# A change to a kernel

A Trainium2 kernel in Tile. Each change is traced through the code before it is run; then its result is given, and at the end why.

## The inputs

From the reference program:

~~~python
D_MODEL = 1024
BATCH = 1
SEQ = 512
DEPTH = 2
GRID_W = 64
CTX_LEN = 256
N_MIXERS = 3
Q_BLOCK = 128
ROPE_THETA = 10000.0
NORM_EPS = 1e-6
N_MOD = 6
MLA_HEADS = 8
MLA_Q_LORA = 512
MLA_KV_LORA = 256
MLA_NOPE = 128
MLA_ROPE = 64
MLA_V = 128
CONV_WIDTH = 3
CONV_DIM = D_MODEL
GQA_HEADS = 16
GQA_KV_HEADS = 8
GQA_HEAD_DIM = 128
MOE_GROUPS = 4
MOE_EXPERTS_PER_GROUP = 8
MOE_EXPERTS = MOE_GROUPS * MOE_EXPERTS_PER_GROUP
MOE_TOP_K = 2
MOE_FF = 512
MOE_BLOCK = 128
kernel_name = "hybrid_mla_conv_gqa_hier_moe_dit"
~~~

The reference program's inputs, by name, type and shape:

~~~text
x: float32 [1, 512, 1024]
c: float32 [1, 1024]
ctx: float32 [1, 256, 1024]
c_ctx: float32 [1024]
w_mod: float32 [2, 1024, 6144]
b_mod: float32 [2, 6144]
norm_mix_g: float32 [2, 1024]
norm_ffn_g: float32 [2, 1024]
mla_w_dq: float32 [1, 1024, 512]
mla_g_q: float32 [1, 512]
mla_w_uq: float32 [1, 512, 1536]
mla_w_dkv: float32 [1, 1024, 320]
mla_g_kv: float32 [1, 256]
mla_w_ukv: float32 [1, 256, 2048]
mla_w_o: float32 [1, 1024, 1024]
conv_w_in: float32 [1, 1024, 3072]
conv_w: float32 [1, 3, 1024]
conv_w_out: float32 [1, 1024, 1024]
gqa_w_qkv: float32 [0, 1024, 4096]
gqa_q_norm_g: float32 [0, 128]
gqa_k_norm_g: float32 [0, 128]
gqa_w_o: float32 [0, 2048, 1024]
moe_w_group: float32 [2, 1024, 4]
moe_b_group: float32 [2, 4]
moe_w_expert: float32 [2, 1024, 32]
moe_b_expert: float32 [2, 32]
moe_w_gate: float32 [2, 32, 1024, 512]
moe_w_up: float32 [2, 32, 1024, 512]
moe_w_down: float32 [2, 32, 512, 1024]
final_norm_g: float32 [1024]
~~~

## The kernel

This version passes the check below. Parts that the changes do not touch are left out, as marked.

~~~python
from contextlib import ExitStack
import numpy as np
import concourse.bass as bass
import concourse.tile as tile
from concourse import mybir
from concourse._compat import with_exitstack
F32 = mybir.dt.float32
F32R = mybir.dt.float32r
BF16 = mybir.dt.bfloat16
I32 = mybir.dt.int32
AF = mybir.ActivationFunctionType
ALU = mybir.AluOpType
AX = mybir.AxisListType.X
PSUM = bass.MemoryType.PSUM
P = 128
D = 1024
SEQ = 512
CTX = 256
NKEY = CTX + SEQ
DEPTH = 2
GRID_W = 64
HEADS = 8
ROPE = 64
NOPE = 128
QL = 512
KVL = 256
EXPERTS = 32
GROUPS = 4
PER = 8
FF = 512
SLOTS = 64
# ... lines 32 to 34 left out
NTAB = 5
C_ID = 0
# ... lines 37 to 49 left out
def _constants():
# ... lines 51 to 67 left out
    for r in range(P):
        a, lo, i = (r % ROPE) // 32, (r % 32) < half, r % half
# ... lines 70 to 74 left out
def backbone(ctx: ExitStack, tc: tile.TileContext, A, out):
    nc = tc.nc
    sync, act, dve, pool, pe = nc.sync, nc.scalar, nc.vector, nc.gpsimd, nc.tensor
    keep = ctx.enter_context(tc.tile_pool(name="keep", bufs=1))
# ... lines 79 to 87 left out
    def split(hi, lo, src, lo_engine=dve):
# ... lines 89 to 112 left out
    ident = kc[:, C_ID:C_ID + P]
    iota = kc[:, C_IOTA:C_IOTA + SEQ]
    i8 = kc[:, C_I8:C_I8 + PER]
    ones = keep.tile([P, P], F32, name="ones")
    dve.memset(ones, 1.0)
    ones_b = keep.tile([P, P], BF16, name="ones_b")
    dve.memset(ones_b, 1.0)
    tri_b = keep.tile([P, P], BF16, name="tri_b")
    bcol = keep.tile([P, DEPTH, 6, 8], F32, name="bcol")
    gcol = keep.tile([P, 2, DEPTH, 8], F32, name="gcol")
    mcol = keep.tile([P, DEPTH, 6, 2, 8], F32, name="mcol")
    R = keep.tile([P, 4, EXPERTS, NTAB], BF16, name="R")
    posm = keep.tile([P, 4, EXPERTS], F32, name="posm")
    novi = keep.tile([1, EXPERTS], I32, name="novi")
    def mod_load(l, g, j):
        wt = wblk(f"wm{l}{g}{j}")
# ... lines 129 to 136 left out
        tps = psum.tile([P, 4, P], F32, tag="s1", name=f"mtp{l}{g}")
# ... lines 138 to 151 left out
    def mod_steps(psum, l, g):
# ... lines 153 to 155 left out
        def step(js):
            mps = psum.tile([P, 512], F32, tag="s1", name=f"mps{l}{g}{js[0]}")
            for j in js:
                mod_product(mps, mv[j], j, j == js[0], j == js[-1])
            m = mps.rearrange("k (p q) -> k p q", q=4)
            if js[0] == 0:
# ... lines 162 to 164 left out
            if js[-1] == 7:
                mod_finish(psum, l, g)
        return load, step
    def diag_rows(diag, col):
        dve.tensor_mul(diag.rearrange("k (p j) -> k p j", j=8),
                       ident.unsqueeze(2).to_broadcast([P, P, 8]),
                       col.unsqueeze(1).to_broadcast([P, P, 8]))
    def rstd_of(sp, ss, n, dim, name):
        v = sp.tile([P, n], F32, tag=f"rv{n}", bufs=2, name=name + "v")
        dve.tensor_scalar(v, ss, 1.0 / dim, EPS, op0=ALU.mult, op1=ALU.add)
        s = sp.tile([P, n], F32, tag=f"rs{n}", bufs=2, name=name + "s")
        act.activation(s, v, AF.Sqrt)
        r = sp.tile([P, n], F32, tag=f"rr{n}", bufs=4, name=name + "r")
        dve.reciprocal(r, s)
# ... lines 179 to 181 left out
        dve.tensor_scalar(t, t, -0.5, 1.5, op0=ALU.mult, op1=ALU.add)
        dve.tensor_mul(r, r, t)
        return r
    def sq_sum(dst, src, width, junk):
        act.activation(junk[:, :width], src, AF.Square, accum_out=dst)
    def transposed(tp, src):
        v = src.rearrange("t (p j) -> t j p", j=8)
        for j in range(8):
            pe.transpose(tp[:, j, :], v[:, j, :], ident)
    gates = {(l, e, i): None for l in range(DEPTH) for e in range(EXPERTS) for i in range(4)}
    downs = {}
    def load_gates(l, n, blk):
        e, h, w = n // 4, n % 4 // 2, ("moe_w_gate", "moe_w_up")[n % 2]
        if e < EXPERTS:
            b = blk(f"gu{l}_{n}", F32).rearrange("p (j f) -> p j f", j=4)
            sync.dma_start(b, A[w][l, e].rearrange("(p j) f -> p j f", j=8)[:, 4 * h:4 * h + 4, :])
            gates[l, e, n % 4] = b
    def load_down(l, e):
        if e < EXPERTS:
            downs[l, e] = []
            for h in range(2):
                b = wblk(f"d{l}_{e}_{h}").rearrange("p (q f) -> p q f", q=2)
                sync.dma_start(b, A["moe_w_down"][l, e][256 * h:256 * h + 256].rearrange("(q p) f -> p q f", q=2))
                downs[l, e].append(b)
    def wo_half(w, nm, dh, rawblk, blk):
        wv = w.rearrange("(k p) f -> p k f", p=P)
        raws, hi, lo, steps = [], [], [], []
        def load():
            for kh in range(2):
                raw = rawblk(f"wo{nm}{dh}{kh}")
                sync.dma_start(raw.rearrange("p (k f) -> p k f", k=4),
                               wv[:, 4 * kh:4 * kh + 4, dh * 512:(dh + 1) * 512])
                raws.append(raw)
        def make(kh, k):
            if k == 0:
                hi.append(blk(f"woh{nm}{dh}{kh}", F32R))
                lo.append(blk(f"wol{nm}{dh}{kh}", F32R))
            s = slice(k * 512, (k + 1) * 512)
            split(hi[kh][:, s], lo[kh][:, s], raws[kh][:, s], pool if k % 2 else dve)
        for kh in range(2):
# ... lines 222 to 228 stand in the diff
        gps = psum.tile([P, D], F32, tag="s2", name=f"g1ps{l}")
        for h in range(2):
            pe.matmul(gps[:, h * 512:(h + 1) * 512], ones, diag[:, h * 512:(h + 1) * 512], start=True, stop=True)
        act.copy(g1, gps)
        opt = big(f"opt{l}").rearrange("p (b f) -> p b f", b=4)
        n = 0
        for dh in range(2):
            wh, wl = halves[dh]
            for t in range(4):
                ps = psum.tile([P, 512], F32, tag="s1", name=f"op{l}{dh}{t}")
                for k in range(8):
# ... lines 240 to 245 stand in the diff
                xs = x[t][:, dh * 512:(dh + 1) * 512]
# ... lines 247 to 265 stand in the diff
            xn = hold["xn"][:, t % 2]
            ss = sp.tile([P, 1], F32, tag="ss1", bufs=4, name=f"fs{l}{t}")
# ... lines 268 to 291 stand in the diff
            def new(*shape):
                n = int(np.prod(shape))
                v = tb[:, at[0]:at[0] + n]
                at[0] += n
                if len(shape) == 2:
                    v = v.rearrange("p (a b) -> p a b", b=shape[1])
# ... lines 298 to 395 stand in the diff
            tA, tB = ozblk(f"mA{l}", F32), ozblk(f"mB{l}", F32)
            xTs = [tA[:, i * 1024:(i + 1) * 1024].rearrange("p (j s) -> p j s", j=8) for i in range(2)]
            yst = mp.tile([P, 2, 512], F32R, name=f"yst{l}")
            ohs = mp.tile([P, 512], F32R, name=f"ohs{l}")
            sl, hT = tB[:, :256], tB[:, 256:512]
            g2 = tB[:, 512:1024]
            xTo = tB[:, 1024:1536].rearrange("p (j s) -> p j s", s=SLOTS)
            ys = tB[:, 1536:2048]
            tab = mp.tile([P, EXPERTS + 1, 2], F32, name=f"tab{l}")
            tabh = mp.tile([P, EXPERTS, 2], F32, name=f"tabh{l}")
            sel = mp.tile([P, 2], F32, name=f"sel{l}")
            NB = 2
            def wgt(name, dt):
                return ozblk(name, dt) if int(name.split("_")[1]) % 11 > 8 else big(name, dt)
            def onehot(pos, first, nb, tag):
                pt = mp.tile([P, 4, nb, SLOTS], BF16, tag=f"pt{nb}", bufs=nb, name=f"pt{l}_{tag}")
                dve.tensor_tensor(pt, pos.unsqueeze(3).to_broadcast([P, 4, nb, SLOTS]),
                                  iota[:, first:first + SLOTS].unsqueeze(1).unsqueeze(1).to_broadcast([P, 4, nb, SLOTS]),
                                  op=ALU.is_equal)
                return pt
            def table(pt, r, nb, c0, tag):
                tb = psum.tile([P, nb, NTAB], F32, tag="xt", name=f"tb{l}_{tag}")
                for i in range(nb):
                    for t in range(4):
                        for h in range(2):
                            pe.matmul(tb[64 * h:64 * h + 64, i, :], pt[:, t, i, :], r[:, t, i, :],
                                      start=t == 0, stop=t == 3, tile_position=(0, 64 * h))
                cc = slice(c0, c0 + nb)
# ... lines 424 to 431 stand in the diff
                            pe.matmul(xt[:, j - js[0], :], part(t, w)[:, j, :], pt[:, t].rearrange("p i s -> p (i s)"),
                                      start=j == js[0] and t == 0 and w == 0, stop=j == js[-1] and t == 3 and w == 2)
                def out_():
                    for j in js:
                        act.activation(dst[:, j, :], xt[:, j - js[0], :], AF.Identity,
                                       bias=mcol[:, l, 3, 0, j:j + 1], scale=mcol[:, l, 4, 0, j:j + 1])
                if not evac:
                    return out_
                out_()
            def gate_up(xT, e, n, gu, between):
                c = FF * n // P
                for j in range(8):
                    for s in range(2):
                        w = gates[l, e, j // 4 * 2 + s]
                        for h in range(P // n):
                            pe.matmul(gu[n * h:n * h + n, s, :], xT[:, j, :n], w[:, j % 4, c * h:c * h + c],
                                      start=j == 0 and s == 0, stop=j == 7 and s == 1, tile_position=(0, n * h))
                    if j in between:
                        between[j]()
                act.activation(sl[:, :c], gu[:, 0, :], AF.Silu)
                dve.tensor_mul(sl[:, :c], sl[:, :c], gu[:, 1, :])
            def h_T(n, tag):
                c = FF * n // P
                tp = psum.tile([P, 256], F32, tag="ht", name=f"htp{l}_{tag}")[:, :c]
                for q in range(c // P):
                    pe.transpose(tp[:, q * P:(q + 1) * P], sl[:, q * P:(q + 1) * P], ident)
                act.copy(hT[:, :c], tp)
            def down(e, n, y):
                d = downs[l, e]
                for i in range(2):
                    for k in ((i, i + 2) if n == SLOTS else (i,)):
                        for h in range(2):
                            for u in (range(1) if n == SLOTS else range(2)):
                                at = 64 * h + n * u
                                s = k % 2 * P + k // 2 * 64 if n == SLOTS else n * (2 * u + k)
                                r = k // 2 if n == SLOTS else u
                                pe.matmul(y[at:at + n, :], hT[:, s:s + n], d[r][:, k % 2, 512 * h:512 * h + 512],
                                          start=k == 0, stop=k == (3 if n == SLOTS else 1), tile_position=(0, at))
            def weighted(y, tw, eng):
                dve.scalar_tensor_tensor(ys, y, tw[:, 1:2], g2, op0=ALU.mult, op1=ALU.mult)
                y0, y1 = yst[:, 0], yst[:, 1]
                act.copy(y0[:64], ys[:64])
                act.copy(y1[64:], ys[64:])
                dve.tensor_scalar(ohs, iota, tw[:, 0:1], None, op0=ALU.is_equal)
                eng.tensor_sub(y0[64:], ys[:64], y0[:64].bitcast(F32))
                eng.tensor_sub(y1[:64], ys[64:], y1[64:].bitcast(F32))
            def combine(ns, tag):
                for n in ns:
                    t, h = n // 2, n % 2
                    cps = psum.tile([P, 512], F32, tag="c", bufs=3, name=f"c{l}_{tag}_{n}")
# ... lines 482 to 484 left out
            def block(e, pos, first, tag):
                pt = onehot(pos, first, 1, tag)
                xr = psum.tile([P, 512], F32, tag="xt", name=f"xr{l}_{tag}")
                for t in range(4):
                    for w in range(3):
                        for h in range(2):
                            pe.matmul(xr[64 * h:64 * h + 64, :], pt[:, t, 0, :], part(t, w)[:, 4 * h:4 * h + 4, :],
                                      start=t == 0 and w == 0, stop=t == 3 and w == 2, tile_position=(0, 64 * h))
                act.copy(ys, xr)
                table(pt, R[:, :, e:e + 1, :], 1, EXPERTS, tag)
# ... lines 495 to 497 left out
                for j in range(4):
                    for h in range(2):
                        k = 4 * h + j
                        act.activation(xTo[:, k, :], tx[:, j, h], AF.Identity,
                                       bias=mcol[:, l, 3, 0, k:k + 1], scale=mcol[:, l, 4, 0, k:k + 1])
                slo, hTo = ys[:, :256], ys[:, 256:]
                for q in range(2):
                    c = slice(q * P, (q + 1) * P)
                    gu = psum.tile([P, 2, P], F32, tag="o" if q == 0 else "c", bufs=1 if q == 0 else 3, name=f"gu{l}_{tag}{q}")
                    for j in range(8):
                        j = 4 * (j % 2) + j // 2
                        for s in range(2):
                            for h in range(2):
                                pe.matmul(gu[64 * h:64 * h + 64, s], xTo[:, j, :],
                                          gates[l, e, j // 4 * 2 + s][:, j % 4, 256 * h + q * P:256 * h + (q + 1) * P],
                                          start=j == 0 and s == 0, stop=j == 7 and s == 1, tile_position=(0, 64 * h))
                    act.activation(slo[:, c], gu[:, 0], AF.Silu)
                    dve.tensor_mul(slo[:, c], slo[:, c], gu[:, 1])
                y = psum.tile([P, 512], F32, tag="ht", name=f"y{l}_{tag}")
                dve.tensor_scalar(ohs, iota, tab[:, EXPERTS, 0:1], None, op0=ALU.is_equal)
                for q in range(2):
                    c = slice(q * P, (q + 1) * P)
                    tp = psum.tile([P, P], F32, tag="xt", name=f"htp{l}_{tag}{q}")
                    pe.transpose(tp, slo[:, c], ident)
                    act.copy(hTo[:, c], tp)
                    for k in (q, q + 2):
                        for h in range(2):
                            pe.matmul(y[64 * h:64 * h + 64, :], hTo[:, q * P + k // 2 * 64:q * P + k // 2 * 64 + 64],
                                      downs[l, e][k // 2][:, k % 2, 512 * h:512 * h + 512],
                                      start=k == 0, stop=k == 3, tile_position=(0, 64 * h))
                y0, y1 = yst[:, 0], yst[:, 1]
                cs = [slice(q * 256, (q + 1) * 256) for q in range(2)]
                for c in cs:
                    dve.scalar_tensor_tensor(ys[:, c], y[:, c], tab[:, EXPERTS, 1:2], g2[:, c], op0=ALU.mult, op1=ALU.mult)
                    act.copy(y0[:64, c], ys[:64, c])
                    act.copy(y1[64:, c], ys[64:, c])
                for c in cs:
                    dve.tensor_sub(y0[64:, c], ys[:64, c], y0[:64, c].bitcast(F32))
                    dve.tensor_sub(y1[:64, c], ys[64:, c], y1[64:, c].bitcast(F32))
                for q, c in enumerate(cs):
                    for t in range(4):
                        cps = psum.tile([P, 2, 256], F32, tag="c", bufs=3, name=f"c{l}_{tag}_{t}{q}")
# ... lines 540 to 543 left out
            def overflow(e, nv):
                with tc.If(nv > 1):
                    block(e, posm[:, :, e:e + 1], SLOTS, f"o{e}")
                    with tc.If(nv > 2):
                        block(e, posm[:, :, e:e + 1], 2 * SLOTS, f"p{e}")
                        with tc.If(nv > 3):
                            po = mp.tile([P, 4, 1], F32, tag="po", name=f"po{l}_{e}")
                            dve.tensor_scalar_add(po, posm[:, :, e:e + 1], -float(2 * SLOTS))
                            with tc.For_i(3, nv, 1):
                                dve.tensor_scalar_add(po, po, -float(SLOTS))
                                block(e, po, 0, f"q{e}")
            pts = {}
            def tables(b):
                es = slice(b * NB, (b + 1) * NB)
                pts[b] = onehot(posm[:, :, es], 0, NB, f"b{b}")
                def rest():
                    table(pts[b], R[:, :, es, :], NB, b * NB, f"b{b}")
                    for g in range(4):
                        dve.tensor_copy(tabh[32 * g:32 * g + 32, es], tab[64 * (g // 2):64 * (g // 2) + 32, es])
# ... lines 563 to 580 stand in the diff
                between, rest = {}, []
                if more:
                    between[1] = lambda: fetch(pts[b + 1], xTs[(b + 1) % 2], range(j0, j0 + 2), f"b{b + 1}n{n}")
                if e:
                    between[3] = lambda: combine(range(3), f"{e - 1}n{n}")
                    between[5] = lambda: combine(range(3, 6), f"{e - 1}n{n}")
                gu = psum.tile([P, 2, 256], F32, tag="gu", name=f"gu{l}_{e}_{n}")[:, :, :FF * n // P]
                gate_up(xTs[b % 2][:, :, SLOTS * i:SLOTS * i + SLOTS], e, n, gu, between)
                dve.tensor_copy(sel, (tab if n == SLOTS else tabh)[:, e])
                if more:
                    evac = fetch(pts[b + 1], xTs[(b + 1) % 2], range(j0 + 2, j0 + 4), f"b{b + 1}n{n}", False)
                h_T(n, f"{e}n{n}")
                if more:
                    evac()
# ... lines 595 to 597 left out
            for e in range(EXPERTS):
                b = e // NB
                nv = nc.values_load(novi[0:1, e:e + 1], min_val=0, max_val=SEQ // SLOTS)
                y = psum.tile([P, 512], F32, tag="y", name=f"y{l}_{e}")
                with tc.If(nv > 0) as many:
                    expert(e, SLOTS, y)
                    overflow(e, nv)
                with many.Else():
                    expert(e, SLOTS // 2, y)
                if e % 2 and b + 2 < EXPERTS // NB:
                    tables(b + 2)()
                weighted(y, sel, pool)
                if e == EXPERTS - 1:
                    combine(range(8), e)
                for n in range(4 * e + 11, 4 * e + 15):
                    load_gates(l, n, wgt)
                load_down(l, e + 3)
    QW = NOPE + ROPE
    KW = KVL + ROPE
    scale = float(QW ** -0.5)
    st_ps = ExitStack()
    psum_ = st_ps.enter_context(tc.tile_pool(name="ps0", bufs=1, space=PSUM))
    class _PS:
        def __init__(self, p, n2, n1):
            self.p, self.n = p, {"s2": n2, "s1": n1}
        def tile(self, shape, dt, tag, name):
            return self.p.tile(shape, dt, tag=tag, name=name, bufs=self.n[tag])
    ps0 = _PS(psum_, 2, 4)
# ... lines 626 to 629 left out
    with tc.tile_pool(name="start", bufs=1) as sp:
        x0 = load_x("xa")
        cx = sp.tile([P, 2, D], F32, name="cx")
        sync.dma_start(cx, A["ctx"][0].rearrange("(t p) d -> p t d", p=P))
# ... lines 634 to 636 left out
        for h in range(2):
            raw = wblk(f"wdq{h}")
            sync.dma_start(raw.rearrange("p (j f) -> p j f", j=4),
                           A["mla_w_dq"][0].rearrange("(p j) f -> p j f", j=8)[:, 4 * h:4 * h + 4, :])
            wdq.append(raw)
        sync.dma_start(ks, A["consts"][:, C_KEEP:C_START])
        sync.dma_start(kq, A["consts"][:, C_START:])
        gq = sp.tile([P, QL], F32, name="gq")
# ... lines 645 to 655 left out
        mps = ps0.tile([P, 512], F32, tag="s1", name="mps00")
        xsrc = x0 + [cx[:, 0], cx[:, 1]]
        xn = [sp.tile([P, D], F32, tag="xn", bufs=2, name=f"xn{i}") for i in range(6)]
        for g in ((0, 1), (2, 3), (4, 5)):
            ss = sp.tile([P, 2], F32, tag="ss2", bufs=2, name=f"xss{g[0]}")
# ... lines 661 to 663 left out
            for i in g:
                dve.tensor_scalar_mul(xn[i], xsrc[i], r[:, i % 2:i % 2 + 1])
                tp = ps0.tile([P, 8, P], F32, tag="s2", name=f"xtp{i}")
# ... lines 667 to 682 left out
        def modulated(hi, lo, raw, l, r, j, eng=dve):
            dve.tensor_scalar(raw, raw, mcol[:, l, 1, r, j:j + 1], mcol[:, l, 0, r, j:j + 1], op0=ALU.mult, op1=ALU.add)
            split(hi, lo, raw, eng)
        cq = [ps0.tile([P, 512], F32, tag="s1", name=f"cq{i}") for i in range(4)]
# ... lines 687 to 712 left out
        def cq_norms():
            ss = sp.tile([P, 4], F32, name="cqss")
# ... lines 715 to 720 left out
        def cq_T(t):
            tp = ps0.tile([P, 4, P], F32, tag="s1", name=f"cqtp{t}")
# ... lines 723 to 739 left out
        def ckv_norm(p, os):
            ss = sp.tile([P, 2], F32, tag="ss2", bufs=2, name=f"ckss{p}")
# ... lines 742 to 767 left out
        def ckv_T(t):
            tp = ps0.tile([P, 2, P], F32, tag="s1", name=f"cktp{t}")
# ... lines 770 to 774 left out
        for p in range(3):
            ps = ps0.tile([P, 2, 512], F32, tag="s2", name=f"ckv{p}")
# ... lines 777 to 794 left out
    with tc.tile_pool(name="att", bufs=1) as sp:
# ... lines 796 to 799 left out
        oT = [None] * 4
# ... lines 801 to 824 left out
        def q_nope(h):
            uH, uL, _ = parts[h // 2]
            ps = ps0.tile([P, SEQ], F32, tag="s1", name=f"q{h}")
# ... lines 828 to 831 left out
        def q_rope(hp):
            uH, uL, _ = parts[hp]
            ps = ps0.tile([P, SEQ], F32, tag="s1", name=f"qrp{hp}")
# ... lines 835 to 843 left out
            sw = ps0.tile([P, SEQ], F32, tag="s1", name=f"sw{hp}")
# ... lines 845 to 857 left out
        def values(hp, ts_):
# ... lines 859 to 862 left out
            for t in ts_:
                ps = ps0.tile([P, 2, P], F32, tag="s1", name=f"v{hp}_{t}")
# ... lines 865 to 874 left out
                kps = ps0.tile([P, 512], F32, tag="s1", name=f"k{h}{lo_}")[:, :hi_ - lo_]
# ... lines 876 to 880 left out
        prob, pT = {}, {}
# ... lines 882 to 907 left out
        def prob_T(u):
# ... lines 909 to 914 left out
            for k3 in range(2):
                tp = ps0.tile([P, 3, P], F32, tag="s1", name=f"ptp{u}{k3}")
# ... lines 917 to 924 left out
            av = ps0.tile([P, 256], F32, tag="s1", name=f"av{f}")
# ... lines 926 to 932 left out
        hold = {}
        def rope_a(hp):
            hold[hp] = q_rope(hp)
        def rope_b(hp):
            q_swap(hp, *hold[hp])
# ... lines 938 to 952 left out
        steps = {lg: mod_steps(ps0, *lg) for lg in ((0, 1), (0, 2), (1, 0), (1, 1), (1, 2))}
        before = []
        for u in range(32):
            now, todo = todo[:(2, 2, 1, 1, 2, 1, 1, 1)[u % 8]], todo[(2, 2, 1, 1, 2, 1, 1, 1)[u % 8]:]
            for lg in steps:
                js = [j for l, g, j in before if (l, g) == lg]
                if js:
                    side[u].append(lambda f=steps[lg][1], js=js: f(js))
# ... lines 961 to 971 left out
        for u in range(32 + 1):
# ... lines 973 to 984 left out
            for f in side[u]:
                f()
            if u == 28:
                wo[0] = wo_half(A["mla_w_o"][0], 0, 0, wblk, wblk)
                wo[0][0]()
            if u >= 30:
                for f in wo[0][1][(u - 30) * 3:(u - 29) * 3]:
                    f()
        split(*attend(15))
    st_kv.close()
    bigp = ctx.enter_context(tc.tile_pool(name="big", bufs=12))
    def big(name, dt=F32):
        return bigp.tile([P, TILE * 4 // mybir.dt.size(dt)], dt, tag="blk", name=name)
# ... lines 998 to 1005 stand in the diff
                    f()
                if t == 3:
# ... lines 1008 to 1031 stand in the diff
            cw = sp.tile([P, 3, 8], F32, name="cw")
            with nc.allow_non_contiguous_dma(reason="3 x 1024 taps"):
                act.dma_start(cw, A["conv_w"][0].rearrange("w (m p) -> p w m", p=P))
            win = A["conv_w_in"][0].rearrange("(p j) f -> p j f", j=8)
            raws = {}
            def load_in(mq):
                for s in (1, 2, 0):
                    for h in range(2):
                        raw = wblk(f"wi{mq}{s}{h}")
                        sync.dma_start(raw.rearrange("p (j f) -> p j f", j=4),
                                       win[:, 4 * h:4 * h + 4, s * D + mq * 512:s * D + (mq + 1) * 512])
                        raws[mq, s, h] = raw.rearrange("p (j m c) -> p j m c", j=4, m=4)
            load_in(0)
            aH = [big(f"a1H{i}", F32R).rearrange("p (j t) -> p j t", j=4) for i in range(2)]
            aL = [big(f"a1L{i}", F32R).rearrange("p (j t) -> p j t", j=4) for i in range(2)]
            xT1 = [big(f"x1T{i}").rearrange("p (j t) -> p j t", j=4) for i in range(2)]
            xnb = [big(f"x1n{i}").rearrange("p (b f) -> p b f", b=2) for i in range(2)]
            for i in range(4):
                xn = xnb[i // 2][:, i % 2]
                ss = sp.tile([P, 1], F32, tag="ss1", bufs=4, name=f"yss{i}")
                sq_sum(ss, x1[i], D, xn)
                r = rstd_of(sp, ss, 1, D, f"yr{i}")
                dve.tensor_scalar_mul(xn, x1[i], r)
                tp = ps1.tile([P, 8, P], F32, tag="s2", name=f"ytp{i}")
                transposed(tp, xn)
                for h in range(2):
                    act.copy(xT1[h][:, :, i * P:(i + 1) * P], tp[:, 4 * h:4 * h + 4, :])
            ws_parts = {}
            def split_in(mm, s):
                w = big(f"wis{mm}{s}", F32R).rearrange("p (w j c) -> p w j c", w=2, j=8)
# ... lines 1062 to 1071 left out
            zT = [None] * 4
            wo1 = None
            for mm in range(8):
                if mm % 2 == 0:
                    zT[mm // 2] = ozblk(f"zT{mm // 2}").rearrange("p (w h t) -> p w h t", w=2, h=2)
                cps = {}
                for s in (1, 2, 0):
                    w = ws_parts[mm, s]
                    ps = ps1.tile([P, SEQ], F32, tag="s1", name=f"bcu{mm}{s}")
                    for j in range(8):
                        mm3(ps, w[:, 0, j], w[:, 1, j], aH[j // 4][:, j % 4, :], aL[j // 4][:, j % 4, :], j == 0, j == 7)
                    cps[s] = ps
# ... lines 1084 to 1087 left out
                if mm == 6:
                    wo1 = wo_half(A["conv_w_out"][0], 1, 0, wblk, wblk)
                    wo1[0]()
                if mm == 7:
                    for f in wo1[1]:
                        f()
                z = sp.tile([P, SEQ], F32, tag="z", name=f"z{mm}")
                act.copy(z, cps[1])
                cu = sp.tile([P, SEQ + 2], F32, tag="cu", name=f"cu{mm}")
                dve.memset(cu[:, 0:1], 0.0)
                dve.memset(cu[:, SEQ + 1:], 0.0)
                dve.tensor_mul(cu[:, 1:SEQ + 1], z, cps[2])
                dve.tensor_scalar_mul(z, cu[:, 0:SEQ], cw[:, 0, mm:mm + 1])
                dve.scalar_tensor_tensor(z, cu[:, 1:SEQ + 1], cw[:, 1, mm:mm + 1], z, op0=ALU.mult, op1=ALU.add)
                dve.scalar_tensor_tensor(z, cu[:, 2:SEQ + 2], cw[:, 2, mm:mm + 1], z, op0=ALU.mult, op1=ALU.add)
# ... lines 1103 to 1111 stand in the diff
        for t in range(4):
            if t % 2 == 0:
                ob = big(f"o{t}").rearrange("p (b f) -> p b f", b=2)
            o = ob[:, t % 2]
            ss = sp.tile([P, 1], F32, tag="ss1", bufs=4, name=f"oss{t}")
            sq_sum(ss, x1[t], D, o)
            r = rstd_of(sp, ss, 1, D, f"or{t}")
            dve.scalar_tensor_tensor(o, x1[t], r, fgr, op0=ALU.mult, op1=ALU.mult)
            sync.dma_start(out[0, t * P:(t + 1) * P, :], o)
_INS = ["x", "c", "ctx", "c_ctx", "w_mod", "b_mod", "norm_mix_g", "norm_ffn_g", "mla_w_dq", "mla_g_q", "mla_w_uq",
        "mla_w_dkv", "mla_g_kv", "mla_w_ukv", "mla_w_o", "conv_w_in", "conv_w", "conv_w_out", "moe_w_group",
        "moe_b_group", "moe_w_expert", "moe_b_expert", "moe_w_gate", "moe_w_up", "moe_w_down", "final_norm_g"]
_OUTS = [((1, SEQ, D), "float32")]
def kernel(**inputs):
# ... lines 1126 to 1129 left out
    for name in _INS:
        a = np.ascontiguousarray(inputs[name])
        arrays[f"in_{name}_dram"] = a
        args[name] = nc.dram_tensor(f"in_{name}_dram", a.shape, mybir.dt.from_np(a.dtype), kind="ExternalInput").ap()
    k = _constants()
    arrays["consts_dram"] = k
    args["consts"] = nc.dram_tensor("consts_dram", k.shape, F32, kind="ExternalInput").ap()
# ... lines 1137 to 1143 left out
~~~

## The check

Each version is built for the chip and then run in the instruction-level simulator with its race detector on. The run must end, and the outputs must be finite and agree with the reference within bounds. A version can fail by a data race, a semaphore race, a deadlock, NaN or inf, wrong values, a read of memory that it has not written, or a refusal by the build. The simulator fills memory that was never written with NaN and refuses most reads of bytes that still belong to an earlier tile. Tile gives a tile its slot at its first write; tiles of one tag take their slots in the order in which the code first writes them, while other ready work may be reordered; a deadlock over slots is found when the kernel is built. The race detector takes semaphore waits and drains, with what follows from them, as order. Queue order serves between TensorE's matmuls and transposes, except in the row-tile case below; on another engine it does not order a compute instruction's write after an earlier compute instruction's read, whatever the distance. It also counts as data races, when nothing orders them, two engines on one PSUM bank and 32-partition quadrant, reads included; two matmuls from different row tiles of one tiling mode into one bank and quadrant; and two Pool instructions in which different Q7 cores both read or both write the same 16 partitions, the cores being counted from each operand's start partition. A wait on an engine's compute instruction covers its earlier compute instructions. Most reads of SBUF or PSUM bytes last written under another tensor's name are refused, padding included.

## Change 1, to the kernel above

~~~diff
--- before.py
+++ after.py
@@ -222,7 +222,7 @@
             for k in range(4):
                 steps.append(lambda kh=kh, k=k: make(kh, k))
         return load, steps, hi, lo
-    def out_projection(psum, sp, l, hi, lo, halves, x, big, per_tile):
+    def out_projection(psum, sp, l, hi, lo, halves, x, big, within, per_tile):
         g1b = big(f"g1{l}")
         g1, diag = g1b[:, :D], g1b[:, D:]
         diag_rows(diag, mcol[:, l, 2, 0, :])
@@ -240,6 +240,8 @@
                     s = slice(k % 4 * 512, (k % 4 + 1) * 512)
                     mm3(ps, hi(k)[:, t * P:(t + 1) * P], lo(k)[:, t * P:(t + 1) * P],
                         wh[k // 4][:, s], wl[k // 4][:, s], k == 0, k == 7)
+                    if k == 6:
+                        within(dh, t)
                 tmp = opt[:, n % 4]
                 n += 1
                 dve.tensor_mul(tmp, ps, g1[:, dh * 512:(dh + 1) * 512])
@@ -247,19 +249,20 @@
                 dve.tensor_add(xs, xs, tmp)
                 per_tile(dh, t)
     def router_parts(psum, sp, l, x, big):
-        wr = sp.tile([P, 8, GROUPS + EXPERTS], F32, tag="wr", name=f"wr{l}")
+        NL = GROUPS + EXPERTS
+        wr = sp.tile([P, 8, NL], F32, tag="wr", name=f"wr{l}")
         act.dma_start(wr[:, :, :GROUPS], A["moe_w_group"][l].rearrange("(p j) f -> p j f", j=8))
         act.dma_start(wr[:, :, GROUPS:], A["moe_w_expert"][l].rearrange("(p j) f -> p j f", j=8))
-        bg = sp.tile([P, GROUPS], F32, tag="bg", name=f"bg{l}")
-        act.dma_start(bg, A["moe_b_group"][l].partition_broadcast(P))
-        be = sp.tile([P, EXPERTS], F32, tag="be", name=f"be{l}")
-        act.dma_start(be, A["moe_b_expert"][l].partition_broadcast(P))
-        lg = sp.tile([P, 4, GROUPS + EXPERTS], F32, tag="lg", name=f"lg{l}")
+        bias = sp.tile([P, NL], F32, tag="bge", name=f"bge{l}")
+        act.dma_start(bias[:, :GROUPS], A["moe_b_group"][l].partition_broadcast(P))
+        act.dma_start(bias[:, GROUPS:], A["moe_b_expert"][l].partition_broadcast(P))
+        lg = sp.tile([P, 4, NL], F32, tag="lg", name=f"lg{l}")
+        one_ = sp.tile([P, 1], F32, tag="one", name=f"one{l}")
         hold = {}
         fparts = [big(f"fp{l}{i}", BF16).rearrange("p (w f) -> p w f", w=4) for i in range(3)]
         def part(t, w):
             return (fparts[t][:, w] if t < 3 else fparts[w][:, 3]).rearrange("k (j p) -> k j p", j=8)
-        def one(t):
+        def norm(t):
             if t == 0:
                 hold["xn"] = big(f"xn{l}").rearrange("p (b f) -> p b f", b=2)
                 hold["fT"] = big(f"fT{l}").rearrange("p (b j t) -> p b j t", b=2, j=8)
@@ -268,24 +271,38 @@
             sq_sum(ss, x[t], D, xn)
             r = rstd_of(sp, ss, 1, D, f"fr{l}{t}")
             dve.tensor_scalar_mul(xn, x[t], r)
+            if t == 3:
+                act.activation(one_, ss, AF.Exp, scale=0.0)
         def parts_of(t):
             v = hold["xn"][:, t % 2].rearrange("k (p j) -> k j p", j=8)
+            eng = pool if t == 3 else dve
             for w in range(3):
-                act.copy(part(t, w), v)
+                if t == 3 and w == 0:
+                    act.copy(part(t, w), v)
+                else:
+                    eng.tensor_copy(part(t, w), v)
                 if w < 2:
-                    dve.tensor_sub(v, v, part(t, w))
-        def two(t):
+                    eng.tensor_sub(v, v, part(t, w))
+        def turn(t):
             xn, fT = hold["xn"][:, t % 2], hold["fT"][:, t % 2]
             tp = psum.tile([P, 8, P], F32, tag="s2", name=f"ftp{l}{t}")
             transposed(tp, xn)
             for j in range(8):
-                act.activation(fT[:, j], tp[:, j, :], AF.Identity,
-                               bias=mcol[:, l, 3, 0, j:j + 1], scale=mcol[:, l, 4, 0, j:j + 1])
-            ps = psum.tile([P, GROUPS + EXPERTS], F32, tag="s1", name=f"lgp{l}{t}")
+                m, b = mcol[:, l, 4, 0, j:j + 1], mcol[:, l, 3, 0, j:j + 1]
+                if j < 4:
+                    act.activation(fT[:, j], tp[:, j, :], AF.Identity, bias=b, scale=m)
+                else:
+                    dve.tensor_scalar(fT[:, j], tp[:, j, :], m, b, op0=ALU.mult, op1=ALU.add)
+        def logits(t):
+            fT = hold["fT"][:, t % 2]
+            ps = psum.tile([P, P], F32, tag="s1", name=f"lgp{l}{t}")
             for j in range(8):
-                pe.matmul(ps, fT[:, j, :], wr[:, j, :], start=j == 0, stop=j == 7)
-            act.copy(lg[:, t, :], ps)
-            parts_of(t)
+                pe.matmul(ps[:NL], wr[:, j, :], fT[:, j, :], start=j == 0, stop=j == 7)
+            lT = sp.tile([P, P], F32, tag="lT", name=f"lT{l}{t}")
+            act.copy(lT[:NL], ps[:NL])
+            pt = psum.tile([P, NL], F32, tag="s1", name=f"lgt{l}{t}")
+            pe.transpose(pt, lT[:NL], ident[:NL, :NL])
+            act.copy(lg[:, t, :], pt)
         def route():
             tb = big(f"rtmp{l}")
             at = [0]
@@ -298,98 +315,105 @@
                 elif len(shape) == 3:
                     v = v.rearrange("p (a b c) -> p a b c", b=shape[1], c=shape[2])
                 return v
-            def softmax(src, w):
-                m, e, s = new(4), new(4, w), new(4)
-                dve.tensor_reduce(m, src, axis=AX, op=ALU.max)
-                dve.tensor_sub(e, src, m.unsqueeze(2).to_broadcast([P, 4, w]))
-                act.activation(e, e, AF.Exp)
-                dve.tensor_reduce(s, e, axis=AX, op=ALU.add)
-                dve.reciprocal(s, s)
-                dve.tensor_mul(e, e, s.unsqueeze(2).to_broadcast([P, 4, w]))
-                return e
-            def first_max(v, w):
-                m, q, k, o = new(4), new(4, w), new(4), new(4, w)
-                dve.tensor_reduce(m, v, axis=AX, op=ALU.max)
-                dve.tensor_tensor(q, v, m.unsqueeze(2).to_broadcast([P, 4, w]), op=ALU.is_lt)
-                iw = i8[:, :w].unsqueeze(1).to_broadcast([P, 4, w])
-                dve.scalar_tensor_tensor(q, q, 100.0, iw, op0=ALU.mult, op1=ALU.add)
-                dve.tensor_reduce(k, q, axis=AX, op=ALU.min)
-                dve.tensor_tensor(o, iw, k.unsqueeze(2).to_broadcast([P, 4, w]), op=ALU.is_equal)
-                return o
-            def dot(a, b, w):
-                t, s = new(4, w), new(4)
-                dve.tensor_mul(t, a, b)
-                dve.tensor_reduce(s, t, axis=AX, op=ALU.add)
-                return s
-            gp = softmax(lg[:, :, :GROUPS], GROUPS)
-            gb = new(4, GROUPS)
-            dve.tensor_add(gb, gp, bg.unsqueeze(1).to_broadcast([P, 4, GROUPS]))
-            gh = first_max(gb, GROUPS)
-            gw = dot(gp, gh, GROUPS)
-            sel, eb = new(4, PER), new(4, PER)
-            big4 = new(4, PER, GROUPS)
-            ghb = gh.unsqueeze(2).to_broadcast([P, 4, PER, GROUPS])
-            dve.tensor_mul(big4, lg[:, :, GROUPS:].rearrange("p t (g e) -> p t e g", g=GROUPS), ghb)
-            dve.tensor_reduce(sel, big4, axis=AX, op=ALU.add)
-            big5 = new(4, PER, GROUPS)
-            dve.tensor_mul(big5, be.rearrange("p (g e) -> p e g", g=GROUPS).unsqueeze(1)
-                           .to_broadcast([P, 4, PER, GROUPS]), ghb)
-            dve.tensor_reduce(eb, big5, axis=AX, op=ALU.add)
-            ep = softmax(sel, PER)
-            dve.tensor_add(eb, eb, ep)
-            o1 = first_max(eb, PER)
-            dve.scalar_tensor_tensor(eb, o1, -1e30, eb, op0=ALU.mult, op1=ALU.add)
-            o2 = first_max(eb, PER)
-            oo = new(4, PER)
-            dve.tensor_add(oo, o1, o2)
-            asg, W = new(4, EXPERTS), new(4, EXPERTS)
+            def wide(v, w):
+                return v.unsqueeze(2).to_broadcast([P, v.shape[1], w])
+            def parts2(v):
+                return (v[:, :4 * GROUPS].rearrange("p (t g) -> p t g", g=GROUPS),
+                        v[:, 4 * GROUPS:].rearrange("p (t e) -> p t e", e=PER))
+            def tiled(v):
+                return v[:, :, :GROUPS], v[:, :, GROUPS:].rearrange("p t (g e) -> p t g e", g=GROUPS)
+            m = [new(4), new(4 * GROUPS)]
+            rs = new(4 + 4 * GROUPS)
+            rsum = [rs[:, :4], rs[:, 4:]]
+            prob, sc = new(4 * NL), new(4 * NL)
+            (gp, ep), (gs, es), lgs = parts2(prob), parts2(sc), tiled(lg)
+            gq, gh, gk = new(4, GROUPS), new(4, GROUPS), new(4)
+            q, o, k = new(4 * GROUPS, PER), [new(4 * GROUPS, PER), new(4 * GROUPS, PER)], m[1]
+            ie = i8.unsqueeze(1).to_broadcast([P, 4 * GROUPS, PER])
+            ig = i8[:, :GROUPS].unsqueeze(1).to_broadcast([P, 4, GROUPS])
+            def deep(v):
+                return v.rearrange("p (t g) e -> p t g e", g=GROUPS)
+            def each(f, *vs):
+                for i in range(2):
+                    f(i, (GROUPS, PER)[i], *[v[i] for v in vs])
+            dve.tensor_reduce(m[0], lgs[0], axis=AX, op=ALU.max)
+            dve.tensor_reduce(m[1].rearrange("p (t g) -> p t g", g=GROUPS), lgs[1], axis=AX, op=ALU.max)
+            dve.tensor_sub(gp, lgs[0], wide(m[0], GROUPS))
+            dve.tensor_sub(deep(ep), lgs[1], deep(wide(m[1], PER)))
+            act.activation(prob, prob, AF.Exp)
+            pr = (gp, ep)
+            each(lambda i, w, p: dve.tensor_reduce(rsum[i], p, axis=AX, op=ALU.add), pr)
+            dve.reciprocal(rs, rs)
+            each(lambda i, w, p: dve.tensor_mul(p, p, wide(rsum[i], w)), pr)
+            bt = bias.unsqueeze(1).to_broadcast([P, 4, NL])
+            dve.tensor_add(gs, gp, bt[:, :, :GROUPS])
+            dve.tensor_add(es.rearrange("p (t g) e -> p t (g e)", g=GROUPS), ep.rearrange("p (t g) e -> p t (g e)", g=GROUPS),
+                           bt[:, :, GROUPS:])
+            dve.tensor_reduce(m[0], gs, axis=AX, op=ALU.max)
+            dve.tensor_reduce(m[1], es, axis=AX, op=ALU.max)
+            dve.tensor_tensor(gq, gs, wide(m[0], GROUPS), op=ALU.is_lt)
+            dve.tensor_tensor(q, es, wide(m[1], PER), op=ALU.is_lt)
+            dve.scalar_tensor_tensor(gq, gq, 100.0, ig, op0=ALU.mult, op1=ALU.add)
+            dve.scalar_tensor_tensor(q, q, 100.0, ie, op0=ALU.mult, op1=ALU.add)
+            dve.tensor_reduce(gk, gq, axis=AX, op=ALU.min)
+            dve.tensor_reduce(k, q, axis=AX, op=ALU.min)
+            dve.tensor_tensor(gh, ig, wide(gk, GROUPS), op=ALU.is_equal)
+            dve.tensor_tensor(o[0], ie, wide(k, PER), op=ALU.is_equal)
+            dve.tensor_mul(gq, gp, gh)
+            dve.scalar_tensor_tensor(es, o[0], -1e30, es, op0=ALU.mult, op1=ALU.add)
+            dve.tensor_reduce(m[1], es, axis=AX, op=ALU.max)
+            dve.tensor_tensor(q, es, wide(m[1], PER), op=ALU.is_lt)
+            dve.scalar_tensor_tensor(q, q, 100.0, ie, op0=ALU.mult, op1=ALU.add)
+            dve.tensor_reduce(k, q, axis=AX, op=ALU.min)
+            dve.tensor_tensor(o[1], ie, wide(k, PER), op=ALU.is_equal)
+            dve.tensor_add(q, o[0], o[1])
+            asg = sp.tile([P, 4, EXPERTS], BF16, tag="asg", name=f"asg{l}")
             ghe = gh.unsqueeze(3).to_broadcast([P, 4, GROUPS, PER])
-            def spread(dst, src):
-                dve.tensor_mul(dst.rearrange("p t (g e) -> p t g e", g=GROUPS), ghe,
-                               src.unsqueeze(2).to_broadcast([P, 4, GROUPS, PER]))
-            spread(asg, oo)
-            asg_b = sp.tile([P, 4, EXPERTS], BF16, tag="asgb", name=f"asgb{l}")
-            dve.tensor_copy(asg_b, asg)
+            dve.tensor_mul(asg.rearrange("p t (g e) -> p t g e", g=GROUPS), deep(q), ghe)
             pp = psum.tile([P, 4, EXPERTS], F32, tag="s1", name=f"pp{l}")
             for t in range(4):
                 for u in range(t + 1):
-                    pe.matmul(pp[:, t, :], tri_b if u == t else ones_b, asg_b[:, u, :], start=u == 0, stop=u == t)
+                    pe.matmul(pp[:, t, :], tri_b if u == t else ones_b, asg[:, u, :], start=u == 0, stop=u == t)
             cp = psum.tile([1, EXPERTS], F32, tag="s1", name=f"cp{l}")
             for u in range(4):
-                pe.matmul(cp, ones_b[:, :1], asg_b[:, u, :], start=u == 0, stop=u == 3)
-            w1, w2 = dot(ep, o1, PER), dot(ep, o2, PER)
-            wsum = new(4)
-            dve.tensor_add(wsum, w1, w2)
-            dve.reciprocal(wsum, wsum)
-            wt, t2 = new(4, PER), new(4, PER)
-            for w, o, dst in ((w1, o1, wt), (w2, o2, t2)):
-                dve.tensor_mul(w, w, wsum)
-                dve.tensor_mul(w, w, gw)
-                dve.tensor_mul(dst, o, w.unsqueeze(2).to_broadcast([P, 4, PER]))
-            dve.tensor_add(wt, wt, t2)
-            spread(W, wt)
-            left = W
-            for q in range(3):
-                dve.tensor_copy(R[:, :, :, 2 + q], left)
-                if q < 2:
-                    nxt = new(4, EXPERTS)
-                    dve.tensor_sub(nxt, left, R[:, :, :, 2 + q])
-                    left = nxt
+                pe.matmul(cp, ones_b[:, :1], asg[:, u, :], start=u == 0, stop=u == 3)
+            dve.tensor_reduce(gk, gq, axis=AX, op=ALU.add)
+            w = [new(4, GROUPS), new(4, GROUPS)]
+            for i in range(2):
+                dve.tensor_mul(q, ep, o[i])
+                dve.tensor_reduce(w[i].rearrange("p t g -> p (t g)"), q, axis=AX, op=ALU.add)
             p1 = new(4, EXPERTS)
             dve.scalar_tensor_tensor(p1, pp, 1.0, asg, op0=ALU.add, op1=ALU.mult)
             dve.tensor_scalar_add(posm, p1, -1.0)
-            cmp = new(EXPERTS, PER)[:1]
             cs = new(EXPERTS)[:1]
-            dve.tensor_copy(cs, cp)
-            th = new(PER)[:1]
-            dve.tensor_scalar(th, i8[:1, :], float(SLOTS), 0.0, op0=ALU.mult, op1=ALU.add)
-            dve.tensor_scalar(th[:, :1], th[:, :1], 0.0, float(SLOTS // 2), op0=ALU.mult, op1=ALU.add)
-            dve.tensor_tensor(cmp, cs.unsqueeze(2).to_broadcast([1, EXPERTS, PER]),
-                              th.unsqueeze(1).to_broadcast([1, EXPERTS, PER]), op=ALU.is_gt)
-            dve.tensor_reduce(cs, cmp, axis=AX, op=ALU.add)
-            dve.tensor_copy(novi, cs)
-        return one, two, route, part
-    def moe(l, x, big, part):
+            act.copy(cs, cp)
+            def rest():
+                ws_ = new(4, GROUPS)
+                dve.tensor_add(ws_, w[0], w[1])
+                dve.reciprocal(ws_, ws_)
+                dve.tensor_mul(ws_, ws_, gh)
+                dve.tensor_mul(ws_, ws_, wide(gk, GROUPS))
+                for i in range(2):
+                    dve.tensor_mul(w[i], w[i], ws_)
+                    dve.tensor_mul(o[i], o[i], wide(w[i].rearrange("p t g -> p (t g)"), PER))
+                dve.tensor_add(q, o[0], o[1])
+                left = q.rearrange("p (t g) e -> p t (g e)", g=GROUPS)
+                for n in range(3):
+                    dve.tensor_copy(R[:, :, :, 2 + n], left)
+                    if n < 2:
+                        dve.tensor_sub(left, left, R[:, :, :, 2 + n])
+                cmp = new(EXPERTS, PER)[:1]
+                th = new(PER)[:1]
+                dve.tensor_scalar(th, i8[:1, :], float(SLOTS), 0.0, op0=ALU.mult, op1=ALU.add)
+                dve.tensor_scalar(th[:, :1], th[:, :1], 0.0, float(SLOTS // 2), op0=ALU.mult, op1=ALU.add)
+                dve.tensor_tensor(cmp, cs.unsqueeze(2).to_broadcast([1, EXPERTS, PER]),
+                                  th.unsqueeze(1).to_broadcast([1, EXPERTS, PER]), op=ALU.is_gt)
+                dve.tensor_reduce(cs, cmp, axis=AX, op=ALU.add)
+                dve.tensor_copy(novi, cs)
+                act.activation(cs, cs, AF.Silu)
+            return rest
+        return norm, parts_of, turn, logits, route, part
+    def moe(l, x, big, part, weights):
         with ExitStack() as st:
             psum = st.enter_context(tc.tile_pool(name=f"mps{l}", bufs=1, space=PSUM))
             mp = st.enter_context(tc.tile_pool(name=f"mp{l}", bufs=1))
@@ -424,8 +448,8 @@
                 dve.tensor_reduce(tab[:, cc, 0], tb[:, :, 0:2], axis=AX, op=ALU.add)
                 dve.tensor_scalar_add(tab[:, cc, 0], tab[:, cc, 0], 4096.0)
                 dve.tensor_reduce(tab[:, cc, 1], tb[:, :, 2:5], axis=AX, op=ALU.add)
-            def fetch(pt, dst, js, tag, evac=True):
-                xt = psum.tile([P, len(js), NB * SLOTS], F32, tag="xt", name=f"xt{l}_{tag}_{js[0]}")
+            def fetch(pt, dst, js, tag, evac=True, bank="xt"):
+                xt = psum.tile([P, len(js), NB * SLOTS], F32, tag=bank, name=f"xt{l}_{tag}_{js[0]}")
                 for j in js:
                     for t in range(4):
                         for w in range(3):
@@ -563,18 +587,21 @@
                 return rest
             rest = tables(0)
             for h in range(2):
-                fetch(pts[0], xTs[0], range(4 * h, 4 * h + 4), "b0")
+                fetch(pts[0], xTs[0], range(4 * h, 4 * h + 4), "b0", bank="xt" if h else "o")
+            weights()
             rest()
+            tables(1)()
+            for n in (8, 9, 10):
+                load_gates(l, n, wgt)
             diag = big(f"g2d{l}")[:, :D]
             diag_rows(diag, mcol[:, l, 5, 0, :])
             gps = psum.tile([P, 512], F32, tag="c", bufs=3, name=f"g2ps{l}")
-            for h in range(2):
-                pe.matmul(gps[64 * h:64 * h + 64, :], ones[:, :64], diag[:, h * 512:(h + 1) * 512],
-                          start=True, stop=True, tile_position=(0, 64 * h))
-            act.copy(g2, gps)
-            tables(1)()
-            for n in (8, 9, 10):
-                load_gates(l, n, wgt)
+            def start():
+                for h in range(2):
+                    pe.matmul(gps[64 * h:64 * h + 64, :], ones[:, :64], diag[:, h * 512:(h + 1) * 512],
+                              start=True, stop=True, tile_position=(0, 64 * h))
+                act.copy(g2, gps)
+            start()
             def expert(e, n, y):
                 b, i = e // NB, e % NB
                 more, j0 = b + 1 < EXPERTS // NB, 4 * i
@@ -998,8 +1025,14 @@
     def finish_mixer(psum, sp, l, hi, lo, w, first_half, x):
         load1, steps1, h1, l1 = wo_half(w, l, 1, wblk, big)
         load1()
-        one, two, route, part = router_parts(psum, sp, l, x, big)
+        norm, parts_of, turn, logits, route, part = router_parts(psum, sp, l, x, big)
         work = list(steps1)
+        def within(dh, t):
+            if dh == 1:
+                if t:
+                    turn(t - 1)
+                if t > 1:
+                    logits(t - 2)
         def per_tile(dh, t):
             if dh == 0:
                 for f in work[2 * t:2 * t + 2]:
@@ -1008,24 +1041,26 @@
                     load_down(l, 0)
                     load_down(l, 1)
             else:
-                one(t)
+                norm(t)
                 if t:
-                    two(t - 1)
-        out_projection(psum, sp, l, hi, lo, ((first_half[2], first_half[3]), (h1, l1)), x, big, per_tile)
+                    parts_of(t - 1)
+        out_projection(psum, sp, l, hi, lo, ((first_half[2], first_half[3]), (h1, l1)), x, big, within, per_tile)
         load_down(l, 2)
         for n in range(6):
             load_gates(l, n, big)
-        two(3)
+        turn(3)
+        logits(2)
+        logits(3)
+        parts_of(3)
         for n in range(6, 8):
             load_gates(l, n, big)
-        route()
-        return part
+        return part, route()
     x1 = load_x("xb")
     with tc.tile_pool(name="sm0", bufs=1) as sp:
-        part = finish_mixer(ps0, sp, 0, lambda k: oT[k // 2][:, 0, k % 2, :], lambda k: oT[k // 2][:, 1, k % 2, :],
+        part, rest = finish_mixer(ps0, sp, 0, lambda k: oT[k // 2][:, 0, k % 2, :], lambda k: oT[k // 2][:, 1, k % 2, :],
                      A["mla_w_o"][0], wo[0], x1)
     st_ps.close()
-    moe(0, x1, big, part)
+    moe(0, x1, big, part, rest)
     with tc.tile_pool(name="ps1", bufs=1, space=PSUM) as psum_:
         ps1 = _PS(psum_, 2, 4)
         with tc.tile_pool(name="sm1", bufs=1) as sp:
@@ -1103,9 +1138,9 @@
                 dve.tensor_mul(z, z, cps[0])
                 split(zT[mm // 2][:, 0, mm % 2, :], zT[mm // 2][:, 1, mm % 2, :], z)
         with tc.tile_pool(name="sm1b", bufs=1) as sp:
-            part = finish_mixer(ps1, sp, 1, lambda k: zT[k // 2][:, 0, k % 2, :], lambda k: zT[k // 2][:, 1, k % 2, :],
+            part, rest = finish_mixer(ps1, sp, 1, lambda k: zT[k // 2][:, 0, k % 2, :], lambda k: zT[k // 2][:, 1, k % 2, :],
                          A["conv_w_out"][0], wo1, x1)
-    moe(1, x1, big, part)
+    moe(1, x1, big, part, rest)
     with tc.tile_pool(name="fin", bufs=1) as sp:
         fgr = big("fgr")[:, :D]
         act.dma_start(fgr, A["final_norm_g"].partition_broadcast(P))
~~~

### Trace

1. Diff in order.
- `out_projection` takes `within`, called after the k == 6 product.
- `router_parts` merges `bg` and `be` into `bias` (tag `bge`), adds `one_`, splits `one`/`two` into `norm`, `parts_of`, `turn`, `logits`, moves some copies to `pool`/`dve`, and transposes the logits through `lT` and two `s1` PSUM tiles.
- `route` is rewritten on `rtmp` (a `big` tile), works on all groups at once, and returns a closure `rest`.
- `moe` takes `weights`. The first two fetches use tags `o` and `xt`, and `weights()` sits before `rest()`. `tables(1)()` and gates 8, 9, 10 move ahead of `diag = big(f"g2d{l}")`, and the matmuls into `gps` go into `start()`.
- `finish_mixer` is reordered and returns `part, route()`. Its two callers pass `rest` on.

2. Logits. `pe.matmul(ps[:NL], wr[:, j, :], fT[:, j, :], ...)` has stationary [128, 36] and moving [128, 128], so it gives [36, 128] fp32 in one bank. `act.copy(lT[:NL], ps[:NL])` writes 36 partitions. The transpose reads `lT[:NL]` with `ident[:NL, :NL]` and gives [128, 36]. All 36 columns of `lg[:, t, :]` are written before `route` reads them. The unwritten partitions of `lT` are not read. This closes.

3. Are `parts_of` and `turn` ordered on `xn`? For t = 0, 1, 2, `turn(t)` runs inside the next tile's k loop and `parts_of(t)` follows in `per_tile`. `parts_of` alters `v` in place, but the code traces `turn(t)` first, so the in-place `tensor_sub` is a tracked write after read. For t = 3 the order is `turn(3)`, `logits(2)`, `logits(3)`, `parts_of(3)`. `fT` has two halves: `turn(2)` rewrites half 0 during dh = 1, t = 3, and `logits(0)` was traced at t = 2, so its read is earlier. Pool operands (`xn`, `fparts`) are in SBUF, as the Trainium skill requires of GpSimd. `one_` is written by Exp with scale 0, hence 1. Nothing fails here.

4. Does `rtmp` overflow? Offsets: `m` 4 + 16 = 20; `rs` 20, at 40; `prob` and `sc` 144 each, at 328; `gq`, `gh`, `gk` 36, at 364; `q` and two `o` 384, at 748; `w` 32, at 780; `p1` 128, at 908; `cs` 32, at 940. In `rest`: `ws_` 16, `cmp` 256, `th` 8, ending at 1220. The tile has 2048 columns, since `opt` is viewed as four blocks of 512 from a `big` tile. It fits.

5. Routing values. `k = m[1]`: the `is_lt` reads `m[1]` before the min reduce overwrites it. `gq` is rewritten as `gp * gh` after `gh` has been formed, then `gk` becomes its sum, the group weight. `o[0]` is masked with -1e30 in `es`, then `o[1]` is found. `deep(q) * ghe` keeps only the chosen group. In `rest`, w0 + w1 per group holds the largest-score picks of a softmax, so the reciprocal is of a positive number. `ws_` is masked with `gh` and scaled by `wide(gk, GROUPS)`, giving w·gw/wsum as before. The three-part split into `R` subtracts in place, which keeps the remainder.

6. Does the deferred `rest` read a closed pool's tile? It touches `w`, `o`, `q`, `gh`, `gk`, `cs` (all in `rtmp`, pool `big`, still open), and `R`, `novi`, `i8` (kept). `asg`, `bias`, `lg` of the closed `sm` pool are not used there, and `cp` was copied out in `route`. `weights()` precedes `rest()`, so `R` is written before `table` reads it; `novi` before the first `values_load`. This also closes, but `rtmp` now stays occupied until `weights()` in `moe`.

7. Question: do the `big` slots still suffice? The pool is `bufs=12`, and every `big` tile has tag `blk`. Up to the start of `moe`: `g1`, `opt` and the four split halves end with the projection; `xn` and `fT` end by `parts_of(3)` and `logits(3)`. Live on entry: `fparts` 3; gates n = 0 to 7 through `load_gates(l, n, big)`, 8 tiles; `rtmp` 1. That is 3 + 8 + 1 = 12, all full. The downs come from `wblk` and `mA`, `mB` from `ozblk`.

8. The sequence inside `moe`, before the change: `rtmp` already done, `diag` takes its slot, `act.copy(g2, gps)` ends `diag`, then gate 8 takes that slot. After the change: `weights()` ends `rtmp`, which frees one slot. Then `load_gates(l, 8, wgt)`: the name `gu{l}_8` gives 8 % 11 = 8, which is not > 8, so `wgt` calls `big`. Gates 9 and 10 give 9 and 10, both > 8, so they go to `ozblk`. Gate 8 takes the freed slot: 3 + 9 = 12. Next is `diag = big(f"g2d{l}")`, a thirteenth tile, first written by `diag_rows`.

9. Could some slot come free before `diag` is written? `fparts` are read by `fetch` through `part` for later expert pairs, up to e = 29, so none ends. Gates 0 to 3 are read first by `gate_up` for e = 0, inside `with tc.If(nv > 0)` and its Else; gates 4 to 7 belong to e = 1 and gate 8 to e = 2. So the first release follows expert 0's conditional.

10. Could expert 0 run ahead of `diag`? The If also holds `overflow(0, nv)`, whose `block` reads `g2` in `scalar_tensor_tensor(ys[:, c], ..., g2[:, c], ...)`. `g2` is written by `act.copy(g2, gps)`, which needs the matmuls on `diag`. Those in turn need `diag_rows`, hence a slot, hence gates 0 to 3 released, hence the If, which is scheduled as one unit. The chain closes on itself.

11. Could `diag` get the freed slot before gate 8? Tiles of one tag are first written in code order, and the code writes gate 8 first. `start()` being a closure changes nothing, as it is called at once and the `diag` tile is made before it.

12. Remaining place: the fetch with `bank="o"` has 4 × 128 fp32 = 2 KiB, one bank. The PSUM pool is `bufs=1`, and `o` is otherwise used in `block`, later. No conflict appears.

13. Weighing: arithmetic, bounds, lifetimes and engines of the rewritten router hold. The slot cycle in step 10 is met on every schedule, in layer 0, and should be found while the kernel is built: `g2d0` waits for a slot that only expert 0 can give back, while expert 0's conditional waits on `g2`. The forecast is a deadlock.

Verdict before the run: it deadlocks (chance of passing: 4 in 100).

### Result

The version deadlocked.

~~~text
DeadlockException: Deadlock detected!
Tile g2d0_4080 (needed by I-4081, InstTensorTensor from kernel.py::169) is waiting for a slot of tag 'blk' of pool 'big' (bufs=12); all of that tag's slots are held by fp00_3347, fp01_3348, fp02_3349, gu0_0_3758, gu0_1_3760, gu0_2_3762, gu0_3_3764, gu0_4_3766, gu0_5_3768, gu0_6_3820, gu0_7_3822, gu0_8_4074.
If the tiles on a line above must be live at the same time, raise bufs= for their tag or give some of them another tag.
  line 1174, in kernel: with tile.TileContext(nc) as tc:
~~~

## Trying a fix

Steps 8 to 11 found it: `g2d0_4080`, a thirteenth `blk` tile against bufs=12, waits behind three `fp` and nine `gu0_` tiles. `gu0_8_4074` took the slot that `rtmp` freed. Gate 8 has to follow `diag`; gates 9 and 10 use `ozblk` and may stay.

~~~diff
--- before.py
+++ after.py
@@ -592,5 +592,5 @@
             rest()
             tables(1)()
-            for n in (8, 9, 10):
+            for n in (9, 10):
                 load_gates(l, n, wgt)
             diag = big(f"g2d{l}")[:, :D]
@@ -603,4 +603,5 @@
                 act.copy(g2, gps)
             start()
+            load_gates(l, 8, wgt)
             def expert(e, n, y):
                 b, i = e // NB, e % NB
~~~

On entry 3 + 8 + 1 tiles fill the 12 slots. `weights()` ends `rtmp`, `diag` takes its slot, the two matmuls in `start()` end `diag`, and gate 8 follows, all before expert 0. Both layers share this code. Gates 9 and 10 were not among the waiting tiles, and their order within `ozblk` is unchanged. The remaining risk is a race or wrong values in the rewritten router, which the build failure hid; its printed arithmetic holds. Chance of passing: 85 in 100.

The patched version passed the check.

The run confirms that the kernel builds and that both layers finish with values within bounds; the patched version was not run on a chip. The patch cures the fault: gate 8 asks for its slot only once `diag` has its readers. It gives up only the place of gate 8's load ahead of `diag`. Gates 9 and 10 and `tables(1)()` stay early. Moving the `diag` block and `start()` up above the original loop would give the same slot order.

## Why change 1 failed

The rule that decides the case is the check's own: tiles of one tag are first written in the order of the code, so a tile that must wait for a slot needs an earlier holder whose release does not depend on it. Tile schedules a `tc.If` block as one unit, so everything in expert 0's block, `overflow` included, counts as one dependent.

Before the change `route` had finished with `rtmp`, and `diag` was written and read before gate 8 asked for a slot.

On a chip. The build stops while the instructions are being ordered, so no program exists and nothing reaches a chip.

The trace in hindsight. The forecast was right. Steps 7 to 11 decided it. One detail in step 8 is false: `act.copy(g2, gps)` does not end `diag`, since it reads `gps`; the last readers of `diag` are the matmuls before it. The slot count does not depend on this. The result settles the doubt in step 9, whether a holder could leave earlier, and the one in step 11, whether `diag` could be first. Step 7 took the pools of the downs and of `mA`, `mB` from the names `wblk` and `ozblk`, whose bodies are left out; the list of holders, with none of them in it, bears this out. The failed build never ran the router, so it said nothing on its values; the patched version keeps those lines and passed, which supports their findings on values and lifetimes.

To carry over. When a change moves a load ahead of a short-lived tile of the same tag, count the tag's live tiles at that point and check that some holder can be released without the waiting tile, treating a `tc.If` block as one unit.
